# A change to a kernel

A Trainium2 kernel in Tile for eight cores. Each change is traced through the code before it is run; then its result is given, and at the end why.

## The inputs

From the reference program:

~~~python
D_MODEL = 1024
BATCH = 1
SEQ = 512
DEPTH = 2
MIX_WIDTH = D_MODEL
DIFF_HEADS = 4
DIFF_D = D_MODEL // 16
DIFF_DV = 2 * DIFF_D
GLA_HEADS = 4
GLA_DV = D_MODEL // 8
GLA_DK = GLA_DV // 2
GLA_GATE_RANK = 16
GLA_GATE_NORMALIZER = 16.0
GLA_CHUNK = 64
PEER_HEADS = 8
PEER_N_KEYS = 128
PEER_N_EXPERTS = PEER_N_KEYS * PEER_N_KEYS
PEER_D_KEY = 256
PEER_TOPK = 16
PEER_TOKEN_BLOCK = 128
ATTN_Q_BLOCK = 128
RMS_EPS = 1e-6
IN_SIZES = (
    DIFF_HEADS * 2 * DIFF_D,
    DIFF_HEADS * 2 * DIFF_D,
    DIFF_HEADS * DIFF_DV,
    GLA_HEADS * GLA_DK,
    GLA_HEADS * GLA_DK,
    GLA_HEADS * GLA_DV,
    GLA_HEADS * GLA_DV,
    GLA_GATE_RANK,
)
IN_COLS = sum(IN_SIZES)
kernel_name = "hymba_diffattn_gla_peer"
_drawn_inputs = setup_float32
def setup_float32(seed: int = 0) -> dict:
    key = jax.random.key(0)
    ks = jax.random.split(key, 20)
    def nrm(k, shape, scale):
        return jax.random.normal(k, shape, jnp.float32) * scale
    return {
        "x": nrm(ks[0], (BATCH, SEQ, D_MODEL), 1.0),
        "attn_norm_w": 1.0 + nrm(ks[1], (DEPTH, D_MODEL), 0.02),
        "w_in": nrm(ks[2], (DEPTH, D_MODEL, IN_COLS), D_MODEL ** -0.5),
        "diff_q_norm_w": 1.0 + nrm(ks[3], (DEPTH, DIFF_D), 0.02),
        "diff_k_norm_w": 1.0 + nrm(ks[4], (DEPTH, DIFF_D), 0.02),
        "lambda_q1": nrm(ks[5], (DEPTH, DIFF_D), 0.1),
        "lambda_k1": nrm(ks[6], (DEPTH, DIFF_D), 0.1),
        "lambda_q2": nrm(ks[7], (DEPTH, DIFF_D), 0.1),
        "lambda_k2": nrm(ks[8], (DEPTH, DIFF_D), 0.1),
        "diff_out_norm_w": 1.0 + nrm(ks[9], (DEPTH, DIFF_DV), 0.02),
        "gla_gate_w2": nrm(ks[10], (DEPTH, GLA_GATE_RANK, GLA_HEADS * GLA_DK), GLA_GATE_RANK ** -0.5),
        "gla_gate_b": nrm(ks[11], (DEPTH, GLA_HEADS * GLA_DK), 0.01),
        "gla_out_norm_w": 1.0 + nrm(ks[12], (DEPTH, GLA_DV), 0.02),
        "w_out": nrm(ks[13], (DEPTH, MIX_WIDTH, D_MODEL), MIX_WIDTH ** -0.5),
        "ffn_norm_w": 1.0 + nrm(ks[14], (DEPTH, D_MODEL), 0.02),
        "peer_w_q": nrm(ks[15], (DEPTH, D_MODEL, PEER_HEADS * PEER_D_KEY), D_MODEL ** -0.5),
        "peer_sub_keys": nrm(ks[16], (DEPTH, PEER_HEADS, 2, PEER_N_KEYS, PEER_D_KEY // 2),
                             (PEER_D_KEY // 2) ** -0.5),
        "peer_u": nrm(ks[17], (DEPTH, PEER_N_EXPERTS, D_MODEL), D_MODEL ** -0.5),
        "peer_v": nrm(ks[18], (DEPTH, PEER_N_EXPERTS, D_MODEL), PEER_HEADS ** -0.5),
    }
def setup_float32(seed=0):
    import zlib
    import numpy as np
    out = dict(_drawn_inputs(seed))
    spreads = {}
    factors = {'gla_gate_b': 4.12}
    for name, (base, spread) in spreads.items():
        noise = np.random.default_rng([zlib.crc32(name.encode()), seed]).standard_normal(out[name].shape)
        drawn = base * np.exp(spread * noise) if base else spread * noise
        out[name] = __import__('jax').numpy.asarray(drawn.astype(out[name].dtype))
    for name, factor in factors.items():
        out[name] = (out[name] * factor).astype(out[name].dtype)
    return out
def setup_inputs():
    return {k: jnp.asarray(v).astype(jnp.bfloat16) for k, v in setup_float32(0).items()}
~~~

## The kernel

This version passes the check below. Parts that the changes do not touch are left out, as marked.

~~~python
import math
import ml_dtypes
import numpy as np
import concourse.bass as bass
from concourse import mybir
F32 = mybir.dt.float32
BF = mybir.dt.bfloat16
HF = mybir.dt.float16
I32 = mybir.dt.int32
ALU = mybir.AluOpType
AF = mybir.ActivationFunctionType
AX = mybir.AxisListType
GROUPS = [list(range(8))]
EPS = 1e-6
NEG = -30000.0
AXES = ("core_a", "core_b", "hbm")
def input_shard_spec():
    return {
        "x": (None, AXES, None),
        "peer_u": (None, AXES, None),
        "peer_v": (None, AXES, None),
    }
class Region:
    def __init__(self, pool, base, size):
        self.pool, self.base, self.size, self.cur = pool, base, size, 0
    def t(self, shape, dtype, name):
        n = int(np.prod(shape[1:])) * mybir.dt.size(dtype)
        n = (n + 31) // 32 * 32
        off = self.cur
        self.cur += n
        assert self.cur <= self.size, (name, self.cur, self.size)
        return self.pool.tile(list(shape), dtype, name=name, tag=name, offset=self.base + off)
    def reset(self):
        self.cur = 0
# ... lines 35 to 37 left out
    same = (p[:, None] // 64) == (f[None, :] // 64)
# ... lines 39 to 59 left out
def kernel(tc, ins, outs):
# ... lines 61 to 63 left out
    V, S, P, T = nc.vector, nc.scalar, nc.gpsimd, nc.tensor
    with tc.sbuf_pool(name="sb", bufs=1) as sb, tc.psum_pool(name="ps", bufs=1) as pp:
        W0, X0, U0, V0, ST0, SK0, H0, M0 = 0, 49408, 98560, 131328, 164096, 172288, 176384, 184576
        misc = Region(sb, M0, 212800 - M0)
        vreg = Region(sb, V0, 32768)
        wreg = Region(sb, W0, 49408)
        cnt = [0]
        def bank(name, dt=F32, n=512):
            cnt[0] += 1
            return pp.tile([128, n], dt, name=f"{name}_{cnt[0]}", tag="b", bufs=6)
        def trbank():
            cnt[0] += 1
            return pp.tile([128, 1024], BF, name=f"tr_{cnt[0]}", tag="tr", bufs=2)
        cf = misc.t([128, 392], F32, "cf")
        cb = misc.t([128, 448], HF, "cb")
        idb = misc.t([128, 128], BF, "idb")
# ... lines 80 to 84 left out
        ident, dbase, iota, glam = cb[:, 0:128], cb[:, 128:192], cb[:, 192:320], cb[:, 320:448]
# ... lines 86 to 88 left out
        xT = misc.t([128, 8, 64], F32, "xT")
        hT = misc.t([128, 8, 64], HF, "hT")
        vecT = misc.t([128, 40], F32, "vecT")
# ... lines 92 to 100 left out
        kdblk = misc.t([128, 2, 128], HF, "kdblk")
        pb = misc.t([128, 2, 8, 64], HF, "pb")
        xw = misc.t([128, 8, 64], F32, "xw")
        sq = misc.t([128, 512], BF, "sq")
        rstd = misc.t([128, 64], F32, "rstd")
        xb = misc.t([128, 4, 128], BF, "xb")
        nwt = misc.t([128, 2, 64], F32, "nwt")
        nw2 = misc.t([128, 2, 16], F32, "nw2")
        blk1 = misc.t([128, 128], BF, "blk1")
        V.memset(blk1[:], 0.0)
        for h in range(2):
            V.memset(blk1[h * 64 : h * 64 + 64, h * 64 : h * 64 + 64], 1.0)
        RB, RC, RS = -3.3344031459193815, 4.997372951929578, 7.0914054661253605
        def rsqrt(y, x, scale, tmp):
            n = y.shape[-1]
            a, t = tmp[:, 0, 0:n], tmp[:, 1, 0:n]
            V.tensor_scalar(a, x, scale * RS, EPS * RS, ALU.mult, ALU.add)
            V.tensor_scalar(y.bitcast(I32), a.bitcast(I32), -0.5, 1597463007.0, ALU.mult, ALU.add)
            V.tensor_tensor(t, y, y, ALU.mult)
# ... lines 120 to 123 left out
        SYNC = mybir.DependencyInfo(mybir.DependencyClass.Sync, mybir.DependencyReason.DATA)
        NOSYNC = mybir.DependencyInfo(mybir.DependencyClass.NoSync, mybir.DependencyReason.DATA)
        def load(out, in_, after=None, lim=1300000):
# ... lines 127 to 129 left out
            for j, m in reversed(queue):
                left -= m
                if left < 0:
                    tc.add_manual_dep(i.ins, j.ins.name, SYNC, reason="bounded loads")
                    break
            if after is not None:
                tc.add_manual_dep(i.ins, after.ins.name, SYNC, reason="load after")
            queue.append((i, n))
        def follow(i, j):
            tc.add_manual_dep(i.ins, j.ins.name, NOSYNC, reason="order")
# ... lines 140 to 161 left out
        v_t = [None, None]
        skT = [None, None]
        uT = [None, None]
        def load_w_in(l, after=None, cut=8):
            w = sb.tile([128, 8, 1536], BF, name=f"w_a{l}", tag=f"w_a{l}", offset=W0)
            w2 = sb.tile([128, 8, 1536], BF, name=f"w_b{l}", tag=f"w_b{l}", offset=W0 + 24576)
# ... lines 168 to 172 left out
        def load_w_b(l, ks, after):
            for k in ks:
                load(w_in[l][1][:, k, :], ins["w_in"][l, k * 128 : (k + 1) * 128, 1536:3072], after)
        def load_w_o(l, ks=range(0, 8, 2), after=None):
            if w_o[l] is None:
                w_o[l] = sb.tile([128, 8, 1024], BF, name=f"w_o{l}", tag=f"w_o{l}", offset=X0 + 32768)
            w = w_o[l]
            for k in ks:
                load(w[:, k : k + 2, :], ins["w_out"][l, k * 128 : (k + 2) * 128, :].rearrange("(a p) c -> p a c", p=128), after)
        def load_w_q(l, after=None):
            w = sb.tile([128, 8, 2048], BF, name=f"w_q{l}", tag=f"w_q{l}", offset=X0)
            w_q[l] = w
            for k in range(8):
                load(w[:, k, :], ins["peer_w_q"][l, k * 128 : (k + 1) * 128, :], after, 2600000)
        def load_v(l, after=None):
            w = sb.tile([128, 16, 1024], BF, name=f"v{l}", tag=f"v{l}", offset=V0)
            v_t[l] = w
            for k in range(0, 16, 2):
                load(w[:, k : k + 2, :], ins["peer_v"][l, k * 128 : (k + 2) * 128, :].rearrange("(a p) c -> p a c", p=128), after)
        sks = [None, None]
        us = [None, None]
        def load_sk(l, after=None):
            sks[l] = []
            for half in range(2):
                st = sb.tile([128, 8, 128], BF, name=f"skn{l}{half}", tag=f"skn{l}{half}", offset=ST0 + half * 2048)
                load(st[:], ins["peer_sub_keys"][l, half * 4 : half * 4 + 4].rearrange("h c k d -> k (h c) d"), after)
                sks[l].append(st)
        def tr_sk(l, after):
            t = sb.tile([128, 16, 128], BF, name=f"skT{l}", tag=f"skT{l}", offset=SK0)
            skT[l] = t
            for half in range(2):
                ps = trbank()
                for i in range(8):
                    follow(T.transpose(ps[:, i * 128 : (i + 1) * 128], sks[l][half][:, i, :], idb[:]), after)
                S.copy(t[:, half * 8 : half * 8 + 8, :].rearrange("p a b -> p (a b)"), ps[:])
        def load_u(l, after=None):
            us[l] = [sb.tile([128, 1024], BF, name=f"un{l}{b}", tag=f"un{l}{b}", offset=U0 + b * 2048) for b in range(16)]
            for b in range(16):
                load(us[l][b][:], ins["peer_u"][l, b * 128 : (b + 1) * 128, :], after, 2600000 if l == 0 and b < 2 else 1300000)
        def tr_u(l, bs, after, wide=False, dve=True):
            for b in bs:
                ps = pp.tile([128, 1024], BF, name=f"trw{l}_{b}", tag="b", bufs=6) if wide else trbank()
                for i in range(8):
                    j = T.transpose(ps[:, i * 128 : (i + 1) * 128], us[l][b][:, i * 128 : (i + 1) * 128], idb[:])
                    if after is not None:
                        follow(j, after)
                anchors["tr"] = j
                dst, src = us[l][b][:], ps[:]
                if b % 2 == 0 and dve is not False:
                    j = V.tensor_copy(dst, src)
                    if dve is not True:
                        follow(j, dve)
                else:
                    S.copy(dst, src)
# ... lines 227 to 247 left out
        def small_sums(after):
            for h in range(2):
                follow(V.tensor_copy(pf2[:, h * 8 : h * 8 + 8], pf[:]), after)
            follow(V.tensor_tensor(lamp[:, 0], lamv[:, 0], lamv[:, 1], ALU.mult), after)
            follow(V.tensor_tensor(lamp[:, 1], lamv[:, 2], lamv[:, 3], ALU.mult), after)
            V.tensor_reduce(lams[:], lamp[:].rearrange("p a l d -> p (a l) d"), AX.X, ALU.add)
            for l in range(2):
                follow(V.tensor_scalar(wbc[:, l, :], wbc[:, l, :], 1.0 - lam_init(l), None, ALU.mult), after)
                follow(V.tensor_scalar(wbc[:, 2 + l, :], wbc[:, 2 + l, :], 0.5, None, ALU.mult), after)
        def lambdas(after):
            follow(S.activation(lame[:], lams[:], AF.Exp), after)
            for l in range(2):
                V.tensor_tensor(lams[:, l : l + 1], lame[:, l : l + 1], lame[:, 2 + l : 3 + l], ALU.subtract)
                V.tensor_scalar(lams[:, l : l + 1], lams[:, l : l + 1], lam_init(l), None, ALU.add)
                V.scalar_tensor_tensor(coef[:, l : l + 1], lams[:, l : l + 1], cf[:, 259:260], cf[:, 258:259], ALU.mult, ALU.add)
        ps = bank("vec")
        T.matmul(ps[:, 0:40], rows[:, :], idb[0:40, 0:40], start=True, stop=True)
        V.tensor_copy(vecT[:], ps[:, 0:40])
        V.scalar_tensor_tensor(qkw[:], vecT[:, 32:34], 0.125, vecT[:, 34:36], ALU.mult, ALU.mult)
        ps = trbank()
        for k in range(8):
            T.transpose(ps[:, k * 64 : (k + 1) * 64], xn[:, k * 128 : (k + 1) * 128], idb[0:64, 0:64])
        V.tensor_copy(xT[:].rearrange("p a b -> p (a b)"), ps[:, 0:512])
        def lam_init(l):
            return 0.8 - 0.6 * math.exp(-0.3 * l)
        anchors = {}
        def norm_piece(wcol, q, ps):
            xs = xT[:, q * 2 : q * 2 + 2, :]
            V.tensor_tensor(xw[:, q * 2 : q * 2 + 2, :], xs, vecT[:, wcol + q * 2 : wcol + q * 2 + 2].unsqueeze(2).broadcast_to([128, 2, 64]), ALU.mult)
            anchors["sq"] = S.activation(sq[:, q * 128 : q * 128 + 128], xs.rearrange("p a b -> p (a b)"), AF.Square)
            for k in range(2 * q, 2 * q + 2):
                anchors["nrm"] = T.matmul(ps[:, 0:64], ones, sq[:, k * 64 : (k + 1) * 64], start=(k == 0), stop=(k == 7))
        def warm(n, after):
            cnt[0] += 1
            t = pp.tile([128, 512], F32, name=f"warm_{cnt[0]}", tag="tr", bufs=2)
            for _ in range(n):
                follow(T.matmul(t[:, 0:128], ident, ident, start=True, stop=True), after)
        def norm_end(ps):
            rsqrt(rstd[:], ps[:, 0:64], 1.0 / 1024, nwt)
            for q in range(2):
                anchors["hT"] = V.tensor_tensor(hT[:, q * 4 : q * 4 + 4, :], xw[:, q * 4 : q * 4 + 4, :], rstd[:].unsqueeze(1).broadcast_to([128, 4, 64]), ALU.mult)
        def norm(wcol):
            V.tensor_tensor(xw[:], xT[:], vecT[:, wcol : wcol + 8].unsqueeze(2).broadcast_to([128, 8, 64]), ALU.mult)
            anchors["sq"] = S.activation(sq[:], xT[:].rearrange("p a b -> p (a b)"), AF.Square)
            ps = bank("nrm")
            for k in range(8):
                T.matmul(ps[:, 0:64], ones, sq[:, k * 64 : (k + 1) * 64], start=(k == 0), stop=(k == 7))
            norm_end(ps)
        def attention(l, after_tp, after_pay, fill):
            vreg.reset()
            L = f"_{l}"
            w, w2 = w_in[l]
            kT = vreg.t([128, 8, 256], HF, "kT" + L)
            vU = vreg.t([128, 8, 258], F32, "vU" + L)
            vUh = vU[:].bitcast(HF)
            payk = vreg.t([128, 256], HF, "payk" + L)
            payv = vreg.t([128, 258], F32, "payv" + L)
            payh = payv[:].bitcast(HF)
            sqb = vreg.t([128, 512], BF, "sqb" + L)
            nk = vreg.t([128, 3, 256], F32, "nk" + L)
            vg = vreg.t([128, 2, 128], HF, "vg" + L)
            gE = vreg.t([128, 384], F32, "gE" + L)
            gt = vreg.t([128, 128], F32, "gt" + L)
            kiT = vreg.t([128, 128], F32, "kiT" + L)
            sg = nk[:, 0:2, :]
            gs = vreg.t([128, 256], F32, "gs" + L)
            pr = [vreg.t([128, 512], HF, f"pr{i}" + L) for i in range(4)]
            dd = [vreg.t([128, 64], HF, f"dd{i}" + L) for i in range(4)]
            mix = vreg.t([128, 4, 128], HF, "mix" + L)
            mixT = vreg.t([128, 4, 128], HF, "mixT" + L)
# ... lines 318 to 321 left out
            qs = sb.tile([128, 8, 2, 64], HF, name="qs" + L, tag="qs" + L, offset=W0)
# ... lines 323 to 325 left out
            def pe(i):
                if order[0] is not None:
                    follow(i, order[0])
                order[0] = i
# ... lines 330 to 333 left out
            lr, bT = (pp.tile([128, 512], F32, name=n + L, tag="tr", bufs=2) for n in ("lr", "bT"))
            def mm_kq(a, ks):
                for k in ks:
                    for i in range(4):
                        c = (512, 0)[a] + ((i % 2) * 2 + i // 2) * 128
                        pe(T.matmul(kq[a][:, i * 64 : i * 64 + 64], w[:, k, c : c + 128], hT[:, k, :], start=(k == 0 and i == 0), stop=(k == 7 and i == 3)))
            def mm_v(ks):
                for k in ks:
                    for h in range(2):
                        pe(T.matmul(bV[hs[h], 0:256], hT[:, k, :], w[:, k, 1024 + h * 256 : 1280 + h * 256], start=(k == 0), stop=(k == 7)))
            def mm_lr(ks):
                for k in ks:
                    pe(T.matmul(lr[0:16, 0:64], wlr[:, l, k, :], hT[:, k, :], start=(k == 0), stop=(k == 7)))
            def mm_g(ks):
                for k in ks:
                    for h in range(2):
                        pe(T.matmul(bG[hs[h], 0:128], hT[:, k, :], w2[:, k, 256 + h * 128 : 384 + h * 128], start=(k == 0), stop=False))
                    for h in range(2):
                        pe(T.matmul(bG[hs[h], 128:384], hT[:, k, :], w2[:, k, 512 + h * 256 : 768 + h * 256], start=False, stop=(k == 7)))
            def mm_t(ks):
                for k in ks:
                    for n, c in ((0, 0), (1, 256)):
                        for h in range(2):
                            pe(T.matmul(bT[:, n * 128 + h * 64 : n * 128 + h * 64 + 64], w2[:, k, c + h * 128 : c + h * 128 + 128], hT[:, k, :],
                                        start=(k == 0 and n == 0 and h == 0), stop=(k == 7 and n == 1 and h == 1)))
            i_q = [None]
            def norm_kq(a):
                c_ = slice(a * 256, a * 256 + 256)
                S.activation(sqb[:, c_], kq[a][:, 0:256], AF.Square)
                pe(T.matmul(ss[a][:, 0:256], blk1[:], sqb[:, c_], start=True, stop=True))
                rsqrt(nk[:, 2, :], ss[a][:, 0:256], 1.0 / 64, nk)
                if a == 0:
                    i_pk = V.tensor_tensor(payk[:], kq[a][:, 0:256], nk[:, 2, :], ALU.mult)
                    if fill is not None:
                        fill(i_pk)
                else:
                    for m in range(2):
                        s_ = hs[m]
                        i_q[0] = V.scalar_tensor_tensor(qblk[s_, :, m * 64 : m * 64 + 64], kq[a][s_, 0:256].rearrange("p (g t) -> p g t", g=4), qkw[s_, l : l + 1],
                                               nk[s_, 2, :].rearrange("p (g t) -> p g t", g=4), ALU.mult, ALU.mult)
            def gates():
                S.copy(lrT[0:16, :], lr[0:16, 0:64])
                gg = bank("gg")
                for h in range(2):
                    pe(T.matmul(gg[hs[h], 0:128], lrT[:, :], w2a[:, l, h * 128 : h * 128 + 128], start=True, stop=True))
                if l == 1:
                    follow(S.activation(st[:, 60:61], st[:, 61:62], AF.Softplus), anchors["sq"])
                i_sp = S.activation(gt[:], gg[:, 0:128], AF.Softplus, scale=-1.0)
                S.activation(st[:, 62:63], gt[:, 0:1], AF.Exp, scale=-1.0)
                return gg, i_sp
            def sums(gg):
                pe(T.matmul(gg[:, 256:384], cf[:, 128:256], gt[:], start=True, stop=True))
                pe(T.matmul(gg[:, 384:386], gt[:], cf[:, 256:258], start=True, stop=True))
                pe(T.matmul(gg[:, 128:256], gt[:], cf[:, 0:128], start=True, stop=True))
            def payload(gg):
                S.activation(gE[:, 0:128], gg[:, 256:384], AF.Exp)
                V.tensor_copy(vg[:].rearrange("p a b -> p (a b)"), bG[:, 128:384])
                for h in range(2):
                    V.tensor_tensor(kdblk[hs[h], h, :], bG[hs[h], 0:128], gE[hs[h], 0:128], ALU.mult)
                V.tensor_copy(payv[:, 256:258], gg[:, 384:386])
                ub = bank("ub")
                for h in range(2):
                    for p in range(2):
                        T.matmul(ub[hs[p], h * 128 : h * 128 + 128], kdblk[:, h, p * 64 : p * 64 + 64], vg[:, p, :], start=True, stop=True)
                return V.tensor_copy(payh[:, 256:512], ub[:, 0:256])
            sc = []
            def scores():
                for i in range(4):
                    s_ = bank("sc")
                    pe(T.matmul(s_[:], ident, maskadd[:], start=True, stop=False))
                    sc.append(s_)
                for i in range(4):
                    pe(T.matmul(sc[i][:].rearrange("p (r t) -> p r t", r=8), qblk[:, i, :], kT[:, :, i * 64 : i * 64 + 64], start=False, stop=True))
                i_sc = order[0]
                if l == 0:
                    lambdas(i_sp)
                for i in range(4):
                    V.tensor_reduce(st[:, 16 + i : 17 + i], sc[i][:], AX.X, ALU.max, negate=True)
                    S.activation(pr[i][:], sc[i][:], AF.Exp, bias=st[:, 16 + i : 17 + i], accum_out=st[:, 20 + i : 21 + i])
                    V.reciprocal(st[:, 24 + i : 25 + i], st[:, 20 + i : 21 + i])
                    V.tensor_scalar(dd[i][:], dbase, st[:, 24 + i : 25 + i], coef[:, l : l + 1], ALU.mult, ALU.mult)
                return i_sc
            if l == 0:
                for k in range(8):
# ... lines 418 to 421 left out
                mm_lr(range(8))
                norm_kq(1)
                gg, i_sp = gates()
                S.copy(payh[:, 0:256], bV[:, 0:256])
                small_sums(i_q[0])
                mm_g(range(3))
                mm_t(range(3))
                sums(gg)
            else:
                mm_kq(0, range(8))
# ... lines 432 to 435 left out
                mm_v(range(8))
                norm_kq(1)
                gg, i_sp = gates()
                S.copy(payh[:, 0:256], bV[:, 0:256])
                mm_g(range(8))
                sums(gg)
                i_pay = payload(gg)
                mm_t(range(8))
            with tc.collective(replica_groups=GROUPS, shared_outs=[kT[:], vU[:]], sems=2) as cc:
                inc1 = cc.remote_dma_broadcast_einops(kT[:], payk[:], remote_sem=cc.sems[0], repeat="R p f -> S p R f")
                cc.wait_inc(cc.sems[0], inc1, acquire=[kT[:]])
                if l == 0:
                    for k in range(3, 6):
                        mm_g([k])
                        mm_t([k])
                    i_sc = scores()
                    for k in range(6, 8):
                        mm_g([k])
                    i_pay = payload(gg)
                    for k in range(6, 8):
                        mm_t([k])
                inc2 = cc.remote_dma_broadcast_einops(vU[:], payv[:], remote_sem=cc.sems[1], repeat="R p f -> S p R f")
                cc.wait_inc(cc.sems[1], inc2, acquire=[vU[:]])
            if l == 1:
                i_sc = scores()
            after_pay(i_pay)
            bO = pp.tile([128, 512], F32, name="bO" + L, tag="tr", bufs=2)
            S.activation(gE[:, 128:256], gg[:, 128:256], AF.Exp)
            S.activation(gE[:, 256:384], gg[:, 128:256], AF.Exp, scale=-1.0)
            V.scalar_tensor_tensor(qd32[:], bT[:, 0:128], 0.125, gE[:, 128:256], ALU.mult, ALU.mult)
            V.tensor_tensor(kiT[:], bT[:, 128:256], gE[:, 256:384], ALU.mult)
            S.copy(qd16[:], qd32[:])
            at = [bank("at") for _ in range(2)]
            for h in range(2):
                for p in range(2):
                    follow(T.matmul(at[p][hs[h], 0:64], kiT[hs[p], hs[h]], qd32[hs[p], hs[h]], start=True, stop=True), i_sc)
            for h in range(2):
                for p in range(2):
# ... lines 474 to 477 left out
            for k in range(8):
                for h in range(2):
                    i_go = T.matmul(bO[hs[h], 0:256], hT[:, k, :], w2[:, k, 1024 + h * 256 : 1280 + h * 256], start=(k == 0), stop=(k == 7))
                    follow(i_go, i_sc)
            anchors["post"] = i_go
            go = bO[:, 0:256]
            S.activation(sg[:, 0, :], go, AF.Tanh, scale=0.5)
            V.scalar_tensor_tensor(sg[:, 1, :], sg[:, 0, :], 1.0, go, ALU.add, ALU.mult)
            V.tensor_tensor(gs[:].rearrange("p (a e) -> p a e", a=2), sg[:, 1, :].rearrange("p (a e) -> p a e", a=2),
                            wbc[:, 2 + l, :].unsqueeze(1).broadcast_to([128, 2, 128]), ALU.mult)
            bl = vU[:, :, 256:258].rearrange("p r h -> p h r")
            bm, cs, c2, c3 = (cm[:, n, :].rearrange("p (h r) -> p h r", h=2) for n in range(4))
            V.tensor_tensor(bm, bl, pf[:].unsqueeze(1).broadcast_to([128, 2, 8]), ALU.mult)
            V.tensor_tensor_scan(cm[:, 1, :], rst[:], cm[:, 0, :], 0.0, ALU.mult, ALU.add)
            V.tensor_tensor(c2, cs, cs[:, :, 7:8].broadcast_to([128, 2, 8]), ALU.subtract)
            S.activation(c3, c2, AF.Exp, scale=-1.0)
            V.tensor_tensor(cd[:].rearrange("p h r c -> p (h r) c"), cm[:, 3, :].unsqueeze(2).broadcast_to([128, 16, 2]), pf2[:].unsqueeze(2).broadcast_to([128, 16, 2]), ALU.mult)
            def gla_inter():
                for h in range(2):
                    V.tensor_tensor(qs[:, :, h, :].rearrange("p m (a c) -> p m a c", c=2), qd16[:, hs[h]].rearrange("p (a c) -> p a c", c=2).unsqueeze(1).broadcast_to([128, 8, 32, 2]),
                                    cd[:, h, :, :].unsqueeze(2).broadcast_to([128, 8, 32, 2]), ALU.mult)
                for m in range(8):
                    for p in range(2):
                        for h in range(2):
                            T.matmul(og[p][hs[h], 0:128], qs[hs[p], m, h, :],
                                     vUh[hs[p], m, 256 + h * 128 : 384 + h * 128], start=False, stop=(m == 7))
            od = bank("od")
            for p in range(2):
                ap = bank("aT")
                apv = ap[:].rearrange("p (r q) -> p r q", r=8)
                for r in range(8):
                    for h in range(2):
                        i = p * 2 + h
                        T.matmul(apv[hs[h], r, :], pr[i][:, r * 64 : r * 64 + 64], dd[i][:], start=True, stop=True)
                if p == 0:
                    V.tensor_copy(pb[:, p], apv)
                else:
                    S.copy(pb[:, p], apv)
                if p == 0:
                    gla_inter()
            for p in range(2):
                for r in range(8):
                    for h in range(2):
                        i_od = T.matmul(od[hs[h], p * 128 : (p + 1) * 128], pb[hs[h], p, r, :], vUh[hs[h], r, p * 128 : 128 + p * 128], start=(r == 0), stop=(r == 7))
            xf = xT[:].rearrange("p a b -> p (a b)")
            warm(16, i_od)
            os = [t[:, 0:128] for t in og] + [od[:, p * 128 : p * 128 + 128] for p in range(2)]
            for i in range(4):
                S.activation(sqs[:], os[i], AF.Square, accum_out=st[:, 32 + i : 33 + i])
            rsqrt(st[:, 36:40], st[:, 32:36], 1.0 / 128, nw2)
            tm = [bank("tm", HF, 1024) for _ in range(2)]
            po = bank("po")
            for i in range(4):
                a, p = 1 - i // 2, i % 2
                gate = gs[:, p * 128 : (p + 1) * 128] if a else wbc[:, l, :]
                V.scalar_tensor_tensor(mix[:, a * 2 + p, :], os[i], st[:, 36 + i : 37 + i], gate, ALU.mult, ALU.mult)
                T.transpose(tm[a][:, p * 128 : (p + 1) * 128], mix[:, a * 2 + p, :], ident)
# ... lines 535 to 540 left out
            for a in (1, 0):
                for d in range(8):
                    for p in range(2):
                        for h in range(2):
                            i_po = T.matmul(po[:, d * 64 : (d + 1) * 64], w_o[l][:, a * 4 + h * 2 + p, d * 128 : (d + 1) * 128], mixT[:, a * 2 + p, h * 64 : h * 64 + 64],
                                            start=(a == 1 and d == 0 and p == 0 and h == 0), stop=(a == 0 and d == 7 and p == 1 and h == 1))
            warm(8, i_po)
            ps = bank("nrm")
            for q in range(4):
                xs = xf[:, q * 128 : q * 128 + 128]
                V.tensor_tensor(xs, xs, po[:, q * 128 : q * 128 + 128], ALU.add)
            for q in range(4):
                norm_piece(16 + l * 8, q, ps)
            norm_end(ps)
            if after_tp is not None:
                after_tp(anchors["post"])
            return i_po
        def peer(l, after_se, after_g, pre_u, last):
            L = f"_{l}"
            wreg.reset()
            oh = [[wreg.t([128, 16, 128], HF, f"oh{j}{i}" + L) for i in range(3)] for j in range(2)]
            wreg.cur = 32768
            hall = sb.tile([128, 8, 8, 64], HF, name="hall" + L, tag="hall" + L, offset=H0)
            act = sb.tile([128, 16, 512], HF, name="act" + L, tag="act" + L, offset=X0)
            grecv = sb.tile([128, 4, 8, 256], HF, name="gr" + L, tag="gr" + L, offset=X0 + 16384)
            gsend = sb.tile([128, 4, 8, 256], HF, name="gsd" + L, tag="gsd" + L, offset=X0 + 32768)
            ysend = sb.tile([128, 4, 8, 128], HF, name="ysd" + L, tag="ysd" + L, offset=X0 + 16384)
            yrecv = sb.tile([128, 4, 8, 128], HF, name="yr" + L, tag="yr" + L, offset=X0 + 24576)
            qT = wreg.t([128, 16, 64], HF, "qT" + L)
            se = wreg.t([128, 8, 128], F32, "se" + L)
            s2 = wreg.t([128, 2, 128], F32, "s2" + L)
            mm = wreg.t([128, 8, 16], F32, "mm" + L)
            ic = wreg.t([128, 8, 16], I32, "ic" + L)
            cand = wreg.t([128, 4, 50], F32, "cand" + L)
            code = wreg.t([128, 4, 50], I32, "code" + L)
            cd2 = wreg.t([128, 2, 50], F32, "cd2" + L)
            bst = wreg.t([128, 4, 16], F32, "bst" + L)
            pst = wreg.t([128, 4, 16], F32, "pst" + L)
            pk = wreg.t([128, 4, 50], F32, "pk" + L)
            ex = wreg.t([128, 4, 50], F32, "ex" + L)
# ... lines 581 to 584 left out
            with tc.collective(replica_groups=GROUPS, shared_outs=[hall[:]], sems=1) as cc:
                inc = cc.remote_dma_broadcast_einops(hall[:].rearrange("p r k t -> p r (k t)"), hT[:].rearrange("p k t -> p (k t)"),
                                                     remote_sem=cc.sems[0], repeat="R p f -> S p R f")
                cc.wait_inc(cc.sems[0], inc, acquire=[hall[:]])
            EARLY = 6
            def dense(es):
# ... lines 591 to 634 left out
            for a0, na, nb in ((0, 1, 16), (1, 1, 8), (2, 1, 5), (3, 1, 4), (4, 1, 3), (5, 3, 2), (8, 8, 1)):
                n = na * nb
                for dst, src, op in ((cand, mv, ALU.add), (code, iv, ALU.bitwise_or)):
                    d = dst[:, :, off : off + n]
                    A_, B_ = src[:, :, 0, a0 : a0 + na], src[:, :, 1, 0:nb]
# ... lines 640 to 681 left out
            with tc.collective(replica_groups=GROUPS, shared_outs=[grecv[:]], sems=4) as cc:
                for q in range(4):
# ... lines 684 to 695 left out
                    inc = cc.remote_dma_broadcast_einops(grecv[:, q], gsend[:, q], remote_sem=cc.sems[q], rearrange="R p S f -> S p R f")
                    cc.wait_inc(cc.sems[q], inc, acquire=[grecv[:, q]])
                    dense([9 + q])
            dense(range(13, 16))
            for e in range(16):
                av = act[:, e, :].rearrange("p (r q t) -> p r q t", r=8, q=4)
                i_w = V.tensor_tensor(av, av, grecv[:, :, :, e * 16 : e * 16 + 16].rearrange("p q r t -> p r q t"), ALU.mult)
                if e == 0:
                    i_w0 = i_w
            after_g(i_w0)
            nps = pp.tile([128, 512], F32, name=f"nps{l}", tag="tr", bufs=2) if not last else None
            def finish(q, after):
                pz = bank("pz")
                for r in range(8):
                    i = T.matmul(pz[:, 0:128], ident, yrecv[:, q, r, :], start=(r == 0), stop=(r == 7))
                    if after is not None:
                        follow(i, after)
                anchors[l] = i
                xs = xT[:, q * 2 : q * 2 + 2, :].rearrange("p a b -> p (a b)")
                if not last:
                    V.tensor_tensor(xs, xs, pz[:, 0:128], ALU.add)
                    return
                V.tensor_tensor(xb[:, q, :], xs, pz[:, 0:128], ALU.add)
                po = bank("pout")
                for b in range(2):
                    T.matmul(po[b * 64 : b * 64 + 64, 0:128], xb[:, q, b * 64 : b * 64 + 64], idb[:], start=True, stop=True)
                V.tensor_copy(yo[:, q, :], po[:, 0:128])
            if last:
                yo = sb.tile([128, 4, 128], BF, name="yo", tag="yo", offset=H0)
                yall = sb.tile([128, 4, 8, 128], BF, name="yall", tag="yall", offset=W0)
            with tc.collective(replica_groups=GROUPS, shared_outs=[yrecv[:]] + ([yall[:]] if last else []), sems=8 if last else 4) as cc:
                def out_piece(q, after):
                    finish(q, after)
                    if last:
                        cc.remote_dma_broadcast_einops(yall[:, q], yo[:, q, :], remote_sem=cc.sems[4 + q], repeat="R p f -> S p R f")
                    else:
                        norm_piece((l + 1) * 8, q, nps)
                for q in range(4):
                    for d in range(2):
                        py = bank("py")
                        db = q * 2 + d
                        for e in range(16):
                            i_v = anchors["py"] = T.matmul(py[:], v_t[l][:, e, db * 128 : (db + 1) * 128], act[:, e, :], start=(e == 0), stop=(e == 15))
                        dst = ysend[:, q, :, d * 64 : d * 64 + 64]
                        src = py[:].rearrange("p (r t) -> p r t", r=8)
                        S.copy(dst, src)
                        if d == 0:
                            i_d0 = i_v
                    inc = cc.remote_dma_broadcast_einops(yrecv[:, q], ysend[:, q], remote_sem=cc.sems[q], rearrange="R p S f -> S p R f")
                    if q > 0:
                        cc.wait_inc(cc.sems[q - 1], inc, acquire=[yrecv[:, q - 1]])
                        out_piece(q - 1, i_d0)
                if not last:
                    tr_u(1, range(6), i_v, wide=True)
                cc.wait_inc(cc.sems[3], inc, acquire=[yrecv[:, 3]])
                out_piece(3, None)
                if last:
                    for q in range(4):
                        cc.wait_inc(cc.sems[4 + q], 16, acquire=[yall[:, q]])
            if last:
                for q in range(4):
                    for b in range(2):
                        c = q * 256 + b * 128
                        eng = nc.sync if b == 0 else nc.scalar
                        eng.dma_start(out=out[0, :, c : c + 128].rearrange("(r t) c -> t r c", r=8), in_=yall[b * 64 : b * 64 + 64, q])
            else:
                norm_end(nps)
            return i_v
        def after_key0(i):
            load_w_b(0, range(5, 8), i)
            load_w_o(0)
        def after_pay0(i):
            load_sk(0)
            load_w_q(0)
            load_u(0)
# ... lines 771 to 774 left out
        def after_g0(i):
            load_w_in(1, i)
            load_u(1)
        peer(0, lambda i: load_v(0, i), after_g0, lambda e, i: tr_u(0, [e + 2] if e < 14 else [], i, dve=False), False)
        load_sk(1, anchors["hT"])
        load_w_o(1, after=anchors["hT"])
        tr_u(1, range(6, 8), anchors["nrm"], dve=False)
        warm(8, anchors["tr"])
        attention(1, None, lambda i: load_w_q(1, i), None)
        tr_sk(1, anchors["nrm"])
        tr_u(1, [8], anchors["nrm"], dve=False)
        peer(1, lambda i: load_v(1, i), lambda i: None, lambda e, i: tr_u(1, [e + 9] if e < 7 else [], i, dve=False), True)
~~~

## The check

Each version is built for the chip and then run in the instruction-level simulator with its race detector on. The run must end, and the outputs must be finite and agree with the reference within bounds. A version can fail by a data race, a semaphore race, a deadlock, NaN or inf, wrong values, a read of memory that it has not written, or a refusal by the build. The simulator fills memory that was never written with NaN and refuses most reads of bytes that still belong to an earlier tile. Tile gives a tile its slot at its first write; tiles of one tag take their slots in the order in which the code first writes them, while other ready work may be reordered; a deadlock over slots is found when the kernel is built.

## Change 1, to the kernel above

~~~diff
--- before.py
+++ after.py
@@ -103,7 +103,7 @@
         xw = misc.t([128, 8, 64], F32, "xw")
         sq = misc.t([128, 512], BF, "sq")
         rstd = misc.t([128, 64], F32, "rstd")
-        xb = misc.t([128, 4, 128], BF, "xb")
+        xb = misc.t([128, 512], BF, "xb")
         nwt = misc.t([128, 2, 64], F32, "nwt")
         nw2 = misc.t([128, 2, 16], F32, "nw2")
         blk1 = misc.t([128, 128], BF, "blk1")
@@ -271,11 +271,11 @@
         def lam_init(l):
             return 0.8 - 0.6 * math.exp(-0.3 * l)
         anchors = {}
-        def norm_piece(wcol, q, ps):
-            xs = xT[:, q * 2 : q * 2 + 2, :]
-            V.tensor_tensor(xw[:, q * 2 : q * 2 + 2, :], xs, vecT[:, wcol + q * 2 : wcol + q * 2 + 2].unsqueeze(2).broadcast_to([128, 2, 64]), ALU.mult)
-            anchors["sq"] = S.activation(sq[:, q * 128 : q * 128 + 128], xs.rearrange("p a b -> p (a b)"), AF.Square)
-            for k in range(2 * q, 2 * q + 2):
+        def norm_piece(wcol, k0, n, ps):
+            xs = xT[:, k0 : k0 + n, :]
+            V.tensor_tensor(xw[:, k0 : k0 + n, :], xs, vecT[:, wcol + k0 : wcol + k0 + n].unsqueeze(2).broadcast_to([128, n, 64]), ALU.mult)
+            anchors["sq"] = S.activation(sq[:, k0 * 64 : (k0 + n) * 64], xs.rearrange("p a b -> p (a b)"), AF.Square)
+            for k in range(k0, k0 + n):
                 anchors["nrm"] = T.matmul(ps[:, 0:64], ones, sq[:, k * 64 : (k + 1) * 64], start=(k == 0), stop=(k == 7))
         def warm(n, after):
             cnt[0] += 1
@@ -298,11 +298,13 @@
             L = f"_{l}"
             w, w2 = w_in[l]
             kT = vreg.t([128, 8, 256], HF, "kT" + L)
-            vU = vreg.t([128, 8, 258], F32, "vU" + L)
-            vUh = vU[:].bitcast(HF)
+            vA = vreg.t([128, 8, 256], HF, "vA" + L)
+            Uf = vreg.t([128, 8, 130], F32, "Uf" + L)
+            U = Uf[:].bitcast(HF)
             payk = vreg.t([128, 256], HF, "payk" + L)
-            payv = vreg.t([128, 258], F32, "payv" + L)
-            payh = payv[:].bitcast(HF)
+            payv = vreg.t([128, 256], HF, "payv" + L)
+            payu = vreg.t([128, 130], F32, "payu" + L)
+            payh = payu[:].bitcast(HF)
             sqb = vreg.t([128, 512], BF, "sqb" + L)
             nk = vreg.t([128, 3, 256], F32, "nk" + L)
             vg = vreg.t([128, 2, 128], HF, "vg" + L)
@@ -390,12 +392,12 @@
                 V.tensor_copy(vg[:].rearrange("p a b -> p (a b)"), bG[:, 128:384])
                 for h in range(2):
                     V.tensor_tensor(kdblk[hs[h], h, :], bG[hs[h], 0:128], gE[hs[h], 0:128], ALU.mult)
-                V.tensor_copy(payv[:, 256:258], gg[:, 384:386])
+                V.tensor_copy(payu[:, 128:130], gg[:, 384:386])
                 ub = bank("ub")
                 for h in range(2):
                     for p in range(2):
                         T.matmul(ub[hs[p], h * 128 : h * 128 + 128], kdblk[:, h, p * 64 : p * 64 + 64], vg[:, p, :], start=True, stop=True)
-                return V.tensor_copy(payh[:, 256:512], ub[:, 0:256])
+                return V.tensor_copy(payh[:, 0:256], ub[:, 0:256])
             sc = []
             def scores():
                 for i in range(4):
@@ -422,7 +424,7 @@
                 mm_lr(range(8))
                 norm_kq(1)
                 gg, i_sp = gates()
-                S.copy(payh[:, 0:256], bV[:, 0:256])
+                S.copy(payv[:], bV[:, 0:256])
                 small_sums(i_q[0])
                 mm_g(range(3))
                 mm_t(range(3))
@@ -436,28 +438,31 @@
                 mm_v(range(8))
                 norm_kq(1)
                 gg, i_sp = gates()
-                S.copy(payh[:, 0:256], bV[:, 0:256])
+                S.copy(payv[:], bV[:, 0:256])
                 mm_g(range(8))
                 sums(gg)
                 i_pay = payload(gg)
                 mm_t(range(8))
-            with tc.collective(replica_groups=GROUPS, shared_outs=[kT[:], vU[:]], sems=2) as cc:
+            with tc.collective(replica_groups=GROUPS, shared_outs=[kT[:], vA[:], Uf[:]], sems=3) as cc:
                 inc1 = cc.remote_dma_broadcast_einops(kT[:], payk[:], remote_sem=cc.sems[0], repeat="R p f -> S p R f")
+                inc2 = cc.remote_dma_broadcast_einops(vA[:], payv[:], remote_sem=cc.sems[1], repeat="R p f -> S p R f")
                 cc.wait_inc(cc.sems[0], inc1, acquire=[kT[:]])
                 if l == 0:
-                    for k in range(3, 6):
+                    for k in range(3, 5):
                         mm_g([k])
                         mm_t([k])
                     i_sc = scores()
-                    for k in range(6, 8):
+                    for k in range(5, 8):
                         mm_g([k])
                     i_pay = payload(gg)
-                    for k in range(6, 8):
+                    for k in range(5, 8):
                         mm_t([k])
-                inc2 = cc.remote_dma_broadcast_einops(vU[:], payv[:], remote_sem=cc.sems[1], repeat="R p f -> S p R f")
-                cc.wait_inc(cc.sems[1], inc2, acquire=[vU[:]])
+                inc3 = cc.remote_dma_broadcast_einops(Uf[:], payu[:], remote_sem=cc.sems[2], repeat="R p f -> S p R f")
+                cc.wait_inc(cc.sems[1], inc2, acquire=[vA[:]])
+                cc.wait_inc(cc.sems[2], inc3, acquire=[Uf[:]])
             if l == 1:
                 i_sc = scores()
+                tr_u(1, [8], i_sc, dve=False)
             after_pay(i_pay)
             bO = pp.tile([128, 512], F32, name="bO" + L, tag="tr", bufs=2)
             S.activation(gE[:, 128:256], gg[:, 128:256], AF.Exp)
@@ -485,7 +490,7 @@
             V.scalar_tensor_tensor(sg[:, 1, :], sg[:, 0, :], 1.0, go, ALU.add, ALU.mult)
             V.tensor_tensor(gs[:].rearrange("p (a e) -> p a e", a=2), sg[:, 1, :].rearrange("p (a e) -> p a e", a=2),
                             wbc[:, 2 + l, :].unsqueeze(1).broadcast_to([128, 2, 128]), ALU.mult)
-            bl = vU[:, :, 256:258].rearrange("p r h -> p h r")
+            bl = Uf[:, :, 128:130].rearrange("p r h -> p h r")
             bm, cs, c2, c3 = (cm[:, n, :].rearrange("p (h r) -> p h r", h=2) for n in range(4))
             V.tensor_tensor(bm, bl, pf[:].unsqueeze(1).broadcast_to([128, 2, 8]), ALU.mult)
             V.tensor_tensor_scan(cm[:, 1, :], rst[:], cm[:, 0, :], 0.0, ALU.mult, ALU.add)
@@ -500,7 +505,7 @@
                     for p in range(2):
                         for h in range(2):
                             T.matmul(og[p][hs[h], 0:128], qs[hs[p], m, h, :],
-                                     vUh[hs[p], m, 256 + h * 128 : 384 + h * 128], start=False, stop=(m == 7))
+                                     U[hs[p], m, h * 128 : 128 + h * 128], start=False, stop=(m == 7))
             od = bank("od")
             for p in range(2):
                 ap = bank("aT")
@@ -508,7 +513,7 @@
                 for r in range(8):
                     for h in range(2):
                         i = p * 2 + h
-                        T.matmul(apv[hs[h], r, :], pr[i][:, r * 64 : r * 64 + 64], dd[i][:], start=True, stop=True)
+                        i_at = T.matmul(apv[hs[h], r, :], pr[i][:, r * 64 : r * 64 + 64], dd[i][:], start=True, stop=True)
                 if p == 0:
                     V.tensor_copy(pb[:, p], apv)
                 else:
@@ -518,9 +523,13 @@
             for p in range(2):
                 for r in range(8):
                     for h in range(2):
-                        i_od = T.matmul(od[hs[h], p * 128 : (p + 1) * 128], pb[hs[h], p, r, :], vUh[hs[h], r, p * 128 : 128 + p * 128], start=(r == 0), stop=(r == 7))
+                        i_od = T.matmul(od[hs[h], p * 128 : (p + 1) * 128], pb[hs[h], p, r, :], vA[hs[h], r, p * 128 : 128 + p * 128], start=(r == 0), stop=(r == 7))
             xf = xT[:].rearrange("p a b -> p (a b)")
-            warm(16, i_od)
+            if l == 0:
+                warm(20, i_od)
+            else:
+                tr_u(1, range(9, 11), i_od, dve=False)
+                warm(3, anchors["tr"])
             os = [t[:, 0:128] for t in og] + [od[:, p * 128 : p * 128 + 128] for p in range(2)]
             for i in range(4):
                 S.activation(sqs[:], os[i], AF.Square, accum_out=st[:, 32 + i : 33 + i])
@@ -550,7 +559,7 @@
                 xs = xf[:, q * 128 : q * 128 + 128]
                 V.tensor_tensor(xs, xs, po[:, q * 128 : q * 128 + 128], ALU.add)
             for q in range(4):
-                norm_piece(16 + l * 8, q, ps)
+                norm_piece(16 + l * 8, 2 * q, 2, ps)
             norm_end(ps)
             if after_tp is not None:
                 after_tp(anchors["post"])
@@ -564,8 +573,8 @@
             act = sb.tile([128, 16, 512], HF, name="act" + L, tag="act" + L, offset=X0)
             grecv = sb.tile([128, 4, 8, 256], HF, name="gr" + L, tag="gr" + L, offset=X0 + 16384)
             gsend = sb.tile([128, 4, 8, 256], HF, name="gsd" + L, tag="gsd" + L, offset=X0 + 32768)
-            ysend = sb.tile([128, 4, 8, 128], HF, name="ysd" + L, tag="ysd" + L, offset=X0 + 16384)
-            yrecv = sb.tile([128, 4, 8, 128], HF, name="yr" + L, tag="yr" + L, offset=X0 + 24576)
+            ysend = sb.tile([128, 4096], HF, name="ysd" + L, tag="ysd" + L, offset=X0 + 16384)
+            yrecv = sb.tile([128, 4096], HF, name="yr" + L, tag="yr" + L, offset=X0 + 24576)
             qT = wreg.t([128, 16, 64], HF, "qT" + L)
             se = wreg.t([128, 8, 128], F32, "se" + L)
             s2 = wreg.t([128, 2, 128], F32, "s2" + L)
@@ -704,60 +713,74 @@
                     i_w0 = i_w
             after_g(i_w0)
             nps = pp.tile([128, 512], F32, name=f"nps{l}", tag="tr", bufs=2) if not last else None
-            def finish(q, after):
-                pz = bank("pz")
-                for r in range(8):
-                    i = T.matmul(pz[:, 0:128], ident, yrecv[:, q, r, :], start=(r == 0), stop=(r == 7))
+            pieces = [(0, 2), (2, 2), (4, 2), (6, 1), (7, 1)]
+            NP = len(pieces)
+            ysum = wreg.t([128, 128], F32, "ysum" + L)
+            def part(t, i, m):
+                k0, n = pieces[i]
+                return t[:, k0 * m : (k0 + n) * m]
+            def ex(t, i):
+                return part(t, i, 512).rearrange("p (s f) -> p s f", s=8)
+            def finish(i, after):
+                k0, n = pieces[i]
+                xs = xT[:, k0 : k0 + n, :].rearrange("p a b -> p (a b)")
+                y = ex(yrecv, i)
+                if i < NP - 1:
+                    V.tensor_reduce(ysum[:, 0 : n * 64], y.rearrange("p s f -> p f s"), AX.X, ALU.add)
+                    pz = ysum
+                else:
+                    pz = bank("pz")
+                    for r in range(8):
+                        j = T.matmul(pz[:, 0 : n * 64], ident, y[:, r, :], start=(r == 0), stop=(r == 7))
+                    anchors[l] = j
+                if not last:
+                    V.tensor_tensor(xs, xs, pz[:, 0 : n * 64], ALU.add)
+                    return
+                xbs = part(xb, i, 64)
+                V.tensor_tensor(xbs, xs, pz[:, 0 : n * 64], ALU.add)
+                po = bank("pout")
+                for b in range(n):
+                    j = T.matmul(po[b * 64 : b * 64 + 64, 0:128], xbs[:, b * 64 : b * 64 + 64], idb[:], start=True, stop=True)
                     if after is not None:
-                        follow(i, after)
-                anchors[l] = i
-                xs = xT[:, q * 2 : q * 2 + 2, :].rearrange("p a b -> p (a b)")
-                if not last:
-                    V.tensor_tensor(xs, xs, pz[:, 0:128], ALU.add)
-                    return
-                V.tensor_tensor(xb[:, q, :], xs, pz[:, 0:128], ALU.add)
-                po = bank("pout")
-                for b in range(2):
-                    T.matmul(po[b * 64 : b * 64 + 64, 0:128], xb[:, q, b * 64 : b * 64 + 64], idb[:], start=True, stop=True)
-                V.tensor_copy(yo[:, q, :], po[:, 0:128])
+                        follow(j, after)
+                V.tensor_copy(yo[0 : n * 64, i, :], po[0 : n * 64, 0:128])
             if last:
-                yo = sb.tile([128, 4, 128], BF, name="yo", tag="yo", offset=H0)
-                yall = sb.tile([128, 4, 8, 128], BF, name="yall", tag="yall", offset=W0)
-            with tc.collective(replica_groups=GROUPS, shared_outs=[yrecv[:]] + ([yall[:]] if last else []), sems=8 if last else 4) as cc:
-                def out_piece(q, after):
-                    finish(q, after)
+                yo = sb.tile([128, NP, 128], BF, name="yo", tag="yo", offset=H0)
+                yall = sb.tile([128, NP, 8, 128], BF, name="yall", tag="yall", offset=W0)
+            with tc.collective(replica_groups=GROUPS, shared_outs=[yrecv[:]] + ([yall[:]] if last else []), sems=2 * NP if last else NP) as cc:
+                def out_piece(i, after):
+                    k0, n = pieces[i]
+                    finish(i, after)
                     if last:
-                        cc.remote_dma_broadcast_einops(yall[:, q], yo[:, q, :], remote_sem=cc.sems[4 + q], repeat="R p f -> S p R f")
+                        cc.remote_dma_broadcast_einops(yall[0 : n * 64, i], yo[0 : n * 64, i, :], remote_sem=cc.sems[NP + i], repeat="R p f -> S p R f")
                     else:
-                        norm_piece((l + 1) * 8, q, nps)
-                for q in range(4):
-                    for d in range(2):
+                        norm_piece((l + 1) * 8, k0, n, nps)
+                for i, (k0, n) in enumerate(pieces):
+                    for d in range(n):
                         py = bank("py")
-                        db = q * 2 + d
+                        db = k0 + d
                         for e in range(16):
-                            i_v = anchors["py"] = T.matmul(py[:], v_t[l][:, e, db * 128 : (db + 1) * 128], act[:, e, :], start=(e == 0), stop=(e == 15))
-                        dst = ysend[:, q, :, d * 64 : d * 64 + 64]
-                        src = py[:].rearrange("p (r t) -> p r t", r=8)
-                        S.copy(dst, src)
+                            i_v = T.matmul(py[:], v_t[l][:, e, db * 128 : (db + 1) * 128], act[:, e, :], start=(e == 0), stop=(e == 15))
+                        S.copy(ex(ysend, i)[:, :, d * 64 : d * 64 + 64], py[:].rearrange("p (r t) -> p r t", r=8))
                         if d == 0:
                             i_d0 = i_v
-                    inc = cc.remote_dma_broadcast_einops(yrecv[:, q], ysend[:, q], remote_sem=cc.sems[q], rearrange="R p S f -> S p R f")
-                    if q > 0:
-                        cc.wait_inc(cc.sems[q - 1], inc, acquire=[yrecv[:, q - 1]])
-                        out_piece(q - 1, i_d0)
+                    inc = cc.remote_dma_broadcast_einops(ex(yrecv, i), ex(ysend, i), remote_sem=cc.sems[i], rearrange="R p S f -> S p R f")
+                    if i > 0:
+                        cc.wait_inc(cc.sems[i - 1], inc, acquire=[ex(yrecv, i - 1)])
+                        out_piece(i - 1, i_d0)
                 if not last:
                     tr_u(1, range(6), i_v, wide=True)
-                cc.wait_inc(cc.sems[3], inc, acquire=[yrecv[:, 3]])
-                out_piece(3, None)
+                cc.wait_inc(cc.sems[NP - 1], inc, acquire=[ex(yrecv, NP - 1)])
+                out_piece(NP - 1, None)
                 if last:
-                    for q in range(4):
-                        cc.wait_inc(cc.sems[4 + q], 16, acquire=[yall[:, q]])
+                    for i, (k0, n) in enumerate(pieces):
+                        cc.wait_inc(cc.sems[NP + i], 16, acquire=[yall[0 : n * 64, i]])
             if last:
-                for q in range(4):
-                    for b in range(2):
-                        c = q * 256 + b * 128
-                        eng = nc.sync if b == 0 else nc.scalar
-                        eng.dma_start(out=out[0, :, c : c + 128].rearrange("(r t) c -> t r c", r=8), in_=yall[b * 64 : b * 64 + 64, q])
+                for i, (k0, n) in enumerate(pieces):
+                    for b in range(n):
+                        c = (k0 + b) * 128
+                        eng = nc.sync if (i + b) % 2 == 0 else nc.scalar
+                        eng.dma_start(out=out[0, :, c : c + 128].rearrange("(r t) c -> t r c", r=8), in_=yall[b * 64 : b * 64 + 64, i])
             else:
                 norm_end(nps)
             return i_v
@@ -782,5 +805,5 @@
         warm(8, anchors["tr"])
         attention(1, None, lambda i: load_w_q(1, i), None)
         tr_sk(1, anchors["nrm"])
-        tr_u(1, [8], anchors["nrm"], dve=False)
-        peer(1, lambda i: load_v(1, i), lambda i: None, lambda e, i: tr_u(1, [e + 9] if e < 7 else [], i, dve=False), True)
+        tr_u(1, [11], anchors["nrm"], dve=False)
+        peer(1, lambda i: load_v(1, i), lambda i: None, lambda e, i: tr_u(1, [e + 12] if e < 4 else [], i, dve=False), True)
~~~

### Trace

1. The diff, hunk by hunk.
 - `xb` becomes `[128, 512]` BF, the same 1024 bytes.
 - `norm_piece` takes `k0, n`.
 - `vU`/`payv` split into `vA`, `Uf`, `payv`, `payu` in `vreg`; `payload` writes `payu`, the `bV` copies write `payv`.
 - The attention collective gets three shared outputs and three semaphores; the k split becomes 3..4 / 5..7.
 - Layer 1 gains `tr_u(1, [8], i_sc)` before `bO`; `bl`, `gla_inter` and `od` read `Uf`, `U`, `vA`.
 - `warm(16)` becomes `warm(20)`, or `tr_u` of 9..10 plus `warm(3)`.
 - `ysend`/`yrecv` are flat `[128, 4096]`; five pieces replace four; a new tile `ysum` comes from `wreg`; `ex` becomes a function; `yo`/`yall` have five entries; semaphores are NP or 2*NP.
 - The output DMAs run over pieces; the tail `tr_u` calls are renumbered.

2. Does `vreg` still fit? Before: `vU` 8*258*4 = 8256, `payv` 1032 padded to 1056. After: `vA` 4096 + `Uf` 8*130*4 = 4160, total 8256; `payv` 512 + `payu` 520 padded to 544, total 1056. The sum is unchanged.

3. Are all bytes of the new payloads written before sending? `payv[:]` takes all 256 columns from `bV[:, 0:256]`. `payh[:, 0:256]` covers F32 columns 0..127 of `payu`, and `payu[:, 128:130]` covers the rest. The readers: `U[.., m, h*128 : 128+h*128]` stays in HF 0..255, `Uf[:, :, 128:130]` reads the decay columns, and `vA[.., r, p*128 : 128+p*128]` reads V. `vA` and `Uf` are both acquired, on `cc.sems[1]` and `cc.sems[2]`, before the block ends. In this collective each semaphore has one broadcast, so no other broadcast of the block can meet a wait.

4. Layer 0 k coverage: `mm_g` and `mm_t` run 0..2, then 3..4, then 5..7. The last `mm_g` (k=7, stop) precedes `payload`, and `mm_t` k=7 follows. All eight are issued.

5. Tag "tr" has two slots. In layer 1, `lr` and `bT` hold both when `tr_u(1, [8], ...)` asks. `lr` is freed after `S.copy(lrT...)`, long before. Then `bO` takes the slot freed by the transpose copy or by `bT`, whose readers (`qd32`, `kiT`) need only `gE`. Later, the two banks for 9..10 need `bO` free at most once; its readers are the Tanh and the `sg` product. No cycle arises here.

6. Coverage of `us[1]`: 0..5 wide, 6..7, then 8, 9..10, 11, and `e + 12` for e<4 gives 12..15. Each is transposed once.

7. Pieces: (0,2),(2,2),(4,2),(6,1),(7,1). `part(yrecv, i, 512)` gives columns 0..1023, 1024..2047, 2048..3071, 3072..3583, 3584..4095; `ex` reshapes them to 8 x 128 or 8 x 64. `ysend` d=0,1 fills both 64-column halves; n=1 fills its one half. `norm_piece` starts at k=0 and stops at k=7. The wait for piece i-1 uses piece i's `inc`, including across the 128-to-64 width change at i=3. The literal 16 for `yall` matches one broadcast each. Nothing printed makes `inc` depend on width.

8. Does `def ex` break users of the tile `ex`? The tile serves the left-out top-k code, which runs before the rebinding; the later calls all want the function. The name resolves.

9. `finish`, legality: `V.tensor_reduce` over X of a strided fp16 SBUF view into F32 SBUF sums the eight sources; the following add has two SBUF inputs both starting at partition 0. For n=1, `yo[0:64, i]` is written and only 64 partitions are broadcast, acquired and read. These close.

10. Where does `ysum` lie? In `peer`, `wreg.cur = 32768`, then `qT` 2048, `se` 4096, `s2` 1024, `mm` 512, `ic` 512, `cand` 800, `code` 800, `cd2` 416, `bst` 256, `pst` 256, `pk` 800, `ex` 800: 12320, so the cursor is at 45088 or beyond, with lines 581 to 584 left out. The region is 49408 bytes, so a 512-byte `ysum` must start at or below 48896 for the assert to hold. It therefore starts between 45088 and 48896 from W0.

11. Who else owns those bytes? `w2` is `[128, 8, 1536]` BF at `offset=W0 + 24576`, 24576 bytes, so bytes 24576..49151. `ysum_0` thus overlaps `w_b1` whatever the left-out tiles are.

12. When is `w_b1` first written? `after_g(i_w0)` calls `after_g0`, which runs `load_w_in(1, i)`. Part of its body is left out, but no other printed call loads `w_in[1][1]`, and `attention(1)` reads it, so with `cut=8` the writes belong to this call. They stand in the code before `ysum` is allocated and first written, and wait on `i_w0`. The loads need older `wreg` tiles such as `qT` and `se` free; these were used before the gate exchange.

13. When is `w_b1` released? Its readers are `mm_g`, `mm_t` and the `bO` matmuls of `attention(1)`. Those read `hT`, from `norm_end(nps)` of `peer(0)`, which needs `xT` after `V.tensor_tensor(xs, xs, pz...)`, with `pz = ysum` for pieces 0..3. So: the first write of `ysum_0` waits for `w_b1` to be freed; `w_b1` is freed after `attention(1)`; that needs `hT`; `hT` needs `ysum_0`. The ring is closed.

14. Can reordering avoid it? If `ysum_0` claimed its bytes first, the load would wait for piece 3 and all would run. But the load depends on `i_w0`, the first multiply, and on earlier bounded loads. The reduce needs all sixteen multiplies, 48 or more `py` matmuls of 512 columns, and a remote exchange. The load comes first in the code and is likely ready earlier. In the old code `pz` was a PSUM bank, so no SBUF tile was born here under `w_b1`.

15. Does layer 1 have the same ring? That is clear.

16. Weighing: the splits, counts and semaphores close. The fault met first is the slot ring between `ysum_0` and `w_b1`, likely on the schedule the code order suggests, and it would be found when the kernel is built. Some doubt remains over the load's placement. The forecast is a deadlock.

Verdict before the run: it deadlocks (chance of passing: 21 in 100).

### Result

The version deadlocked.

~~~text
concourse.bass_interp.DeadlockException: Deadlock detected!
Tile ysum_0_1660 (needed by I-1738, InstTensorReduce from kernel.py::729) is waiting for a slot of tag 'ysum_0' (without tag= or offset=, a tile's tag is its name) of pool 'sb' (bufs=1); live tiles on the bytes of that tag's free slots: w_b1_1610.
If tiles on the same bytes must be live at the same time, give one of them other bytes, for example with offset= or a larger ring window.
Core 0, ins I-1739, InstTensorTensor from kernel.py::737 deadlocked waiting for instruction I-1738, InstTensorReduce from kernel.py::729 to complete in instruction I-1739
Core 0, ins I-1740, InstTensorTensor from kernel.py::276 deadlocked waiting for instruction I-1739, InstTensorTensor from kernel.py::737 to complete in instruction I-1740
Core 0, ins I-1741, InstActivation from kernel.py::277 deadlocked waiting for instruction I-1739, InstTensorTensor from kernel.py::737 to complete in instruction I-1741
Core 0, ins I-1742, InstMatmult from kernel.py::279 deadlocked waiting for instruction I-1741, InstActivation from kernel.py::277 to complete in instruction I-1742
Core 0, ins I-1743, InstMatmult from kernel.py::279 deadlocked waiting for instruction I-1741, InstActivation from kernel.py::277 to complete in instruction I-1743
Core 0, ins I-1743, InstMatmult from kernel.py::279 deadlocked waiting for instruction I-1742, InstMatmult from kernel.py::279 to start in instruction I-1743
Core 0, ins I-1782, InstTensorReduce from kernel.py::729 deadlocked waiting for instruction I-1739, InstTensorTensor from kernel.py::737 to complete in instruction I-1782
Core 0, ins I-1782, InstTensorReduce from kernel.py::729 deadlocked waiting for instruction I-1738, InstTensorReduce from kernel.py::729 to complete in instruction I-1782
Core 0, ins I-1783, InstTensorTensor from kernel.py::737 deadlocked waiting for instruction I-1782, InstTensorReduce from kernel.py::729 to complete in instruction I-1783
[cut]
~~~

## Trying a fix

Steps 10 to 13 found this ring: `ysum_0_1660`, needed by the reduce I-1738 at line 729, waits for bytes held by `w_b1_1610`. The sum needs storage outside `w_b1`; `nwt` has exactly 512 bytes and no life across the sums. The message ends cut.

~~~diff
--- before.py
+++ after.py
@@ -716,5 +716,5 @@
             pieces = [(0, 2), (2, 2), (4, 2), (6, 1), (7, 1)]
             NP = len(pieces)
-            ysum = wreg.t([128, 128], F32, "ysum" + L)
+            ysum = nwt[:].rearrange("p a b -> p (a b)")
             def part(t, i, m):
                 k0, n = pieces[i]
~~~

The reduce no longer claims a slot, in either layer, so it cannot wait for `w_b1`. `nwt` is 2 * 64 * 4 = 512 bytes, already allocated, and `norm_end` uses it only before and after the pieces; Tile orders each reduce behind the previous add. The remaining risk is a fault that the ring hid, in the PSUM tags, the ten semaphores of the last collective or the half-height `yall` pieces. None shows in the printed lines. Chance of passing: 85 in 100.

The patched version passed the check.

The pass confirms that taking the sum's storage away from `w_b1` opens the ring; the patched version was not run on a chip. It cures the fault: both layers sum in `nwt`, and nothing of the change is given up. The price is added order against `rsqrt` in `norm_end`, which needs `xT` anyway. That only `norm_end` uses `nwt` holds for the printed lines. Each piece's own columns of `xw` would serve too.

## Why change 1 failed

The rule is that of the message and the check: a tile takes its slot at its first write, and bytes of a live tile are not granted. A scratch tile therefore must not be born on bytes whose live owner can be released only through work that reads the scratch. Before the change the sum lay in `bank("pz")`, in PSUM, so no SBUF tile was born under `w_b1` at this point.

On a chip. The build stops while the instructions are being ordered, so no program exists and nothing reaches a chip.

The trace in hindsight. The forecast was right, by the true cause. Steps 10 to 13 decided it: the overlap, the owner, the release, the ring. The offsets recount: 12320 bytes of printed tiles, cursor 45088, cap 48896.

By its data alone, the first reduce, the one that claims the slot, does not need the "48 or more `py` matmuls" of step 14: piece 0 has two `d` trips of 16, so it needs 32, since `inc` is only a count and `after` no longer binds the reduce. The conclusion stands.

Step 12 rested on the left-out body of `load_w_in` and a guess at `cut=8`; the live `w_b1_1610` settles that the load came first, and with it the doubt in steps 14 and 16. Step 8 and the "last used in `dense`" of step 15 rested on left-out lines; the latter is wrong, since `oh` is last used in the gate exchange and not in `dense`, but that too lies before `yall`; the patched version keeps both pieces of code and passes.

To carry over. When a change adds a scratch tile to a region whose bytes a later phase's prefetch takes over, compare byte ranges, check which tile the code writes first, and follow whether the prefetched tile's last reader depends on the scratch.
